# A change to a kernel

A Trainium2 kernel in raw Bass for eight cores. Each change is traced through the code before it is run; then its result is given, and at the end why.

## The inputs

From the reference program:

~~~python
D_MODEL = 1024
BATCH = 1
SEQ = 512
DEPTH = 1
PLE_DIM = 256
GRID_W = 64
ATTN_HEAD_DIM = 64
ATTN_HEADS = (D_MODEL // 2) // ATTN_HEAD_DIM
ATTN_KV_HEADS = ATTN_HEADS // 4
RET_HEAD_DIM = 128
RET_HEADS = (D_MODEL // 2) // RET_HEAD_DIM
ATTN_Q_W = ATTN_HEADS * ATTN_HEAD_DIM
ATTN_KV_W = ATTN_KV_HEADS * ATTN_HEAD_DIM
RET_W = RET_HEADS * RET_HEAD_DIM
IN_SPLITS = (ATTN_Q_W, ATTN_KV_W, ATTN_KV_W, RET_W, RET_W, RET_W, RET_W, D_MODEL, D_MODEL)
IN_W = ATTN_Q_W + 2 * ATTN_KV_W + 4 * RET_W + 2 * D_MODEL
D_FF = 4 * D_MODEL
Q_BLOCK = 128
RET_CHUNK = 128
ROPE_THETA = 10000.0
NORM_EPS = 1e-6
GN_EPS = 1e-5
kernel_name = "hybrid_gqa_retention_gated_encoder"
_drawn_inputs = setup_inputs
def setup_inputs(seed: int = 0) -> dict:
    key = jax.random.key(seed)
    ks = jax.random.split(key, 20)
    f32 = jnp.float32
    def w(k, shape, fan_in):
        return jax.random.normal(k, shape, f32) * (fan_in ** -0.5)
    def gain(k, shape):
        return 1.0 + 0.05 * jax.random.normal(k, shape, f32)
    gamma0 = 1.0 - 2.0 ** (-5.0 - jnp.arange(RET_HEADS, dtype=f32))
    logit0 = jnp.log(gamma0) - jnp.log1p(-gamma0)
    decay_logit = logit0[None, None, :] + 0.05 * jax.random.normal(ks[5], (DEPTH, 2, RET_HEADS), f32)
    return {
        "x": jax.random.normal(ks[0], (BATCH, SEQ, D_MODEL), f32),
        "p": jax.random.normal(ks[1], (DEPTH, BATCH, SEQ, PLE_DIM), f32),
        "mix_norm": gain(ks[2], (DEPTH, D_MODEL)),
        "w_in": w(ks[3], (DEPTH, D_MODEL, IN_W), D_MODEL),
        "attn_q_norm": gain(ks[4], (DEPTH, ATTN_HEAD_DIM)),
        "attn_k_norm": gain(ks[6], (DEPTH, ATTN_HEAD_DIM)),
        "ret_decay_logit": decay_logit,
        "ret_norm_gain": gain(ks[7], (DEPTH, RET_W)),
        "w_attn_o": w(ks[8], (DEPTH, ATTN_Q_W, D_MODEL), ATTN_Q_W),
        "w_ret_o": w(ks[9], (DEPTH, RET_W, D_MODEL), RET_W),
        "w_out": w(ks[10], (DEPTH, D_MODEL, D_MODEL), D_MODEL),
        "mlp_norm": gain(ks[11], (DEPTH, D_MODEL)),
        "w_up": w(ks[12], (DEPTH, D_MODEL, D_FF), D_MODEL),
        "w_down": w(ks[13], (DEPTH, D_FF, D_MODEL), D_FF),
        "ple_norm": gain(ks[14], (DEPTH, D_MODEL)),
        "w_ple_gate": w(ks[15], (DEPTH, D_MODEL, D_MODEL), D_MODEL),
        "w_ple": w(ks[16], (DEPTH, PLE_DIM, D_MODEL), PLE_DIM),
        "final_norm": gain(ks[17], (D_MODEL,)),
    }
def setup_inputs(seed=0):
    import zlib
    import numpy as np
    out = dict(_drawn_inputs(seed))
    spreads = {}
    factors = {'attn_q_norm': 8.0, 'attn_k_norm': 8.0, 'ret_norm_gain': 3.557, 'ple_norm': 27.29}
    for name, (base, spread) in spreads.items():
        noise = np.random.default_rng([zlib.crc32(name.encode()), seed]).standard_normal(out[name].shape)
        drawn = base * np.exp(spread * noise) if base else spread * noise
        out[name] = __import__('jax').numpy.asarray(drawn.astype(out[name].dtype))
    for name, factor in factors.items():
        out[name] = (out[name] * factor).astype(out[name].dtype)
    return out
~~~

## The kernel

This version passes the check below. Parts that the changes do not touch are left out, as marked.

~~~python
from contextlib import ExitStack
import numpy as np
import concourse.bass as bass
from concourse import mybir
ALU = mybir.AluOpType
ACT = mybir.ActivationFunctionType
AX = mybir.AxisListType
F32 = mybir.dt.float32
I32 = mybir.dt.int32
CORES = 8
P = 128
D = 1024
SEQ = 512
FF = 4 * D
C = 512
TOK = SEQ // CORES
NT = SEQ // P
KD = D // P
HD, NH, KV = 64, 8, 2
RHD, RH = 128, 4
GRID_W = 64
NORM_EPS, GN_EPS = 1e-6, 1e-5
SLAB = 1024
RING = 34
# ... lines 25 to 37 stand in the diff
S_UP0 = S_OUT + 8
S_UP1 = S_UP0 + 8
# ... lines 40 to 44 left out
S_DN3 = S_DN2 + 8
S_PG = S_DN3 + 8
# ... lines 47 to 52 stand in the diff
B_MLP, B_PLE, B_OFF = 0, 8, 16
B_IOTA = B_OFF + 4
# ... lines 55 to 64 left out
R_FIN = 0
R_RET = R_FIN + C
R_QG = R_RET + 2 * RHD
# ... lines 68 to 75 stand in the diff
    with ctx:
        sem = lambda name: ctx.enter_context(nc.semaphore(name))
# ... lines 78 to 109 stand in the diff
        o_t, ry_t = akv_room[:, 0:2 * P], akv_room[:, 2 * P:4 * P]
        ak_t = sb("attn_keys_turned", SEQ)[:, :]
        s_ga = ak_t
        q_t = sb("queries_turned", 4 * P)[:, :]
        mask_room = sb("masks", NT * RH * TOK)
        mask = mask_room[:, :].rearrange("p (t h n) -> p t h n", t=NT, h=RH)
# ... lines 116 to 118 left out
        xt = sb("x_own", C)[:, :]
        pa = sb("parameters_a", A_END)
        two = sb("half_sums", P)[:, :]
# ... lines 122 to 128 stand in the diff
        ms, work = small[:, 10:18], [small[:, 18 + 8 * n:26 + 8 * n] for n in range(5)]
        rs = small[:, 58:66]
        mx, nb, den, rden = (small[:, 66 + 4 * n:70 + 4 * n] for n in range(4))
        lt = small[:, 82:122].rearrange("p (a n) -> p a n", n=8)
        lg = small[:, 122:130]
        stats = small[:, 130:142].rearrange("p (a n) -> p a n", a=2)
# ... lines 135 to 140 stand in the diff
        off, iota = pb[:, B_OFF:B_IOTA], pb[:, B_IOTA:B_P]
        fin_g, ret_g = spread_rows[:, R_FIN:R_RET], spread_rows[:, R_RET:R_QG]
# ... lines 143 to 148 left out
        cos_ao, sin_ao = pb[:, B_OCA:B_OSA], pb[:, B_OSA:B_END]
        ps = [ctx.enter_context(nc.psum_tensor(f"bank{b}", [P, C], F32)) for b in range(8)]
# ... lines 151 to 165 stand in the diff
        s_qs, s_qn, s_rqr, s_rqn, s_qt, s_qte = (sem(n) for n in (
            "queries_scaled", "queries_rotated", "ret_queries_read", "ret_queries_rotated", "queries_turned",
            "queries_turned_copied"))
        s_sc, s_mx, s_exp, s_prob, s_pt, s_pte = (sem(n) for n in (
# ... lines 170 to 179 stand in the diff
        s_mg, s_mt, s_mte = sem("merged_ready"), sem("merged_turned"), sem("merged_turned_copied")
        s_x1, s_x1t, s_x1te = sem("mid_ready"), sem("mid_turned"), sem("mid_turned_copied")
        s_ss1, s_sum1, s_r2 = sem("mid_squares"), sem("mid_squares_summed"), sem("mid_factor")
        s_eps = sem("epsilon_column")
        s_pg_part = [sem(f"last_slab_part{j}_landed") for j in range(2)]
        s_outa, s_x3g, s_r4 = (sem(n) for n in ("out_second_half_ready", "final_x_gained", "final_factor"))
        s_relu, s_ht, s_hte = sem("hidden_relu"), sem("hidden_turned"), sem("hidden_turned_squared")
# ... lines 187 to 194 left out
        def _(sp):
            def first_load(s):
                sp.dma_start(raw[:, s, :], one_slab(s)).then_inc(s_first[s], 16)
            def group_load(s):
                if s >= RING:
                    sp.wait_ge(s_used, s - RING + GROUP)
# ... lines 201 to 207 stand in the diff
            first_load(1)
# ... lines 209 to 211 left out
            sp.dma_start(pb[:, :], par_b).then_inc(s_pb, 16)
            for s in range(4, SLABS - GROUP, GROUP):
                group_load(s)
            for s in range(SLABS - GROUP, SLABS - 1):
                sp.wait_ge(s_used, s - RING + 1)
                sp.dma_start(raw[:, s % RING, :], one_slab(s)).then_inc(s_last[s - SLABS + GROUP], 16)
            sp.wait_ge(s_used, SLABS - RING)
            for j in range(2):
                part = slice(j * C, (j + 1) * C)
                sp.dma_start(raw[:, (SLABS - 1) % RING, part], one_slab(SLABS - 1)[:, part]).then_inc(s_pg_part[j], 16)
            sp.wait_ge(s_fin, 1)
            sp.dma_start(out[:, 0:256], xt[:, 0:256]).then_inc(s_out, 16)
# ... lines 224 to 230 stand in the diff
            def landed(s):
                if s < GROUP:
                    pe.wait_ge(s_first[s], 16)
                elif s >= SLABS - GROUP:
                    pe.wait_ge(s_last[s - SLABS + GROUP], 16)
                else:
                    pe.wait_ge(s_slab[s % RING // GROUP], 16 * (s // RING + (s % RING >= GROUP)))
            def own_slab(s, bank, lhs, first, last):
                landed(s)
                for hh in range(2):
                    m = pe.matmul(ps[bank][hh * TOK:(hh + 1) * TOK, :], lhs, raw[:, s % RING, hh * C:(hh + 1) * C],
                                  start=first, stop=last)
                m.then_inc(s_used, 1)
            def turn(bank, at, src):
                return pe.transpose(ps[bank][:, at:at + P], src, ident)
            own_h = lambda k: xg[:, k, 0:TOK]
# ... lines 247 to 318 stand in the diff
                turn(7, b * P, q_n[:, b * P:(b + 1) * P])
            pe.wait_ge(s_rqn, 1)
# ... lines 321 to 328 stand in the diff
                for v in range(KV):
# ... lines 330 to 336 stand in the diff
                    m = turn(4 + n, t * P, prob[:, n, t * P:(t + 1) * P])
# ... lines 338 to 402 stand in the diff
            for a in range(2):
                m = turn(7, a * P, y_n[:, a * P:(a + 1) * P])
# ... lines 405 to 414 left out
            def eight_slabs(s0, bank, copied):
                for n in range(KD):
                    if n in (0, 4):
# ... lines 418 to 424 stand in the diff
                for n in ks:
# ... lines 426 to 492 left out
        def _(act):
            steps = 0
            def step(ins):
                nonlocal steps
                ins.then_inc(s_act, 1)
# ... lines 498 to 550 stand in the diff
                    if p0 // 32 % 2 == 0:
                        src = part[rows, 0:CORES].unsqueeze(2)
                    else:
# ... lines 554 to 568 stand in the diff
                act.wait_ge(ready, n)
                act.activation(x_sq[:, 0:src.shape[-1]], src, ACT.Square, accum_out=ss[:, col:col + 1]).then_inc(done, 1)
            square_sum(xt, s_x1, 2, 0, s_ss1)
            for f in range(4):
                act.wait_ge(s_used, S_UP[f] + 8)
# ... lines 574 to 604 left out
        def _(dve):
            steps = 0
            def step(ins):
                nonlocal steps
                ins.then_inc(s_dve, 1)
                steps += 1
            def settle():
                dve.wait_ge(s_dve, steps)
# ... lines 613 to 631 left out
            def rsqrt_of_sum(dst, total):
# ... lines 633 to 645 left out
                step(dve.tensor_scalar(c_, a_, h2, b_, ALU.mult, ALU.add))
# ... lines 647 to 681 stand in the diff
            settle()
# ... lines 683 to 695 left out
            settle()
# ... lines 697 to 704 stand in the diff
            step(dve.tensor_tensor(r_sq, r_all, r_all, ALU.mult))
            dve.wait_ge(s_pb, 16)
            dve.wait_ge(s_gains, 2)
# ... lines 708 to 767 left out
            for a, dst in enumerate((q_1, q_2)):
# ... lines 769 to 775 stand in the diff
            for h in range(RH):
# ... lines 777 to 780 left out
                if h < RH - 1:
                    step(ins)
# ... lines 783 to 788 stand in the diff
                settle()
                if n == 0:
                    dve.wait_ge(s_qt, 1)
                dve.tensor_scalar(nb[:, n:n + 1], mx[:, n:n + 1], -(HD ** -0.5), None, ALU.mult).then_inc(s_mx, 1)
            for n in range(4):
                dve.wait_ge(s_exp, n + 1)
# ... lines 795 to 834 stand in the diff
                step(dve.bn_stats(stats[:, a, :], y[:, a * P:(a + 1) * P]))
# ... lines 836 to 847 left out
            dve.tensor_tensor(y_n, y_n, gate_r, ALU.mult).then_inc(s_ry, 1)
# ... lines 849 to 855 stand in the diff
            for c in range(2):
                step(dve.tensor_tensor(s_gr[:, halves[c]], ps[5][:, halves[c]], s_gr[:, halves[c]], ALU.mult))
                settle()
                dve.tensor_tensor(mg[:, halves[c]], mg[:, halves[c]], s_gr[:, halves[c]], ALU.add).then_inc(s_mg, 1)
            def turned_halves(banks, gain, ready, done):
                for c in range(2):
                    dve.wait_ge(ready, c + 1)
                    blocks = slice(2 * c, 2 * c + 2)
# ... lines 864 to 866 left out
                    else:
                        ins = dve.tensor_tensor(turned[:, blocks, :, :], src,
                                                gain[:, blocks, :].unsqueeze(3).to_broadcast([P, 2, 2, TOK]), ALU.mult)
# ... lines 870 to 876 stand in the diff
            dve.wait_ge(s_sum1, 1)
            step(dve.tensor_scalar(ms[:, 0:1], ps[2][:, 0:1], 1.0 / D, NORM_EPS, ALU.mult, ALU.add))
            settle()
            dve.reciprocal(r2, ms[:, 0:1]).then_inc(s_r2, 1)
            dve.wait_ge(s_used, S_DN3 + 8)
# ... lines 882 to 913 left out
def token_order(c):
    own = np.arange(c * TOK, (c + 1) * TOK)
    return np.concatenate([own, np.arange(0, c * TOK), np.arange((c + 1) * TOK, SEQ)])
# ... lines 917 to 933 left out
def pack(w_in, w_attn_o, w_ret_o, w_out, w_up, w_down, w_ple_gate, w_ple):
    a, kv, r = NH * HD, KV * HD, RH * RHD
    ends = np.cumsum([0, a, kv, kv, r, r, r, r, D, D])
    aq, wk, wv, rq, rkw, rvw, rgw, ga, gr = (w_in[:, ends[n]:ends[n + 1]] for n in range(9))
    rows = lambda w: w.reshape(-1, P, w.shape[1])
    def several(w, n):
        k, width = w.shape[0] // P, w.shape[1]
        return w.reshape(k // n, n, P, width).transpose(0, 2, 1, 3).reshape(k // n, P, n * width)
# ... lines 942 to 944 left out
    w_attn_o = w_attn_o.reshape(KV, 2, 2, HD, D).transpose(1, 2, 0, 3, 4).reshape(a, D)
    turned = lambda w: rows(w)[K_ORDER]
    def last_gate(first, width, n, bank):
        w = turned(w_ple_gate).reshape(KD, P, 2, C)[:, :, :, first:first + width].reshape(KD // n, n, P, 2 * width)
        return w.transpose(0, 2, 1, 3).reshape(KD // n, P, 2 * n * width)
# ... lines 950 to 959 stand in the diff
    from concourse.bass_utils import run_bass_kernel_spmd
    a = {k: np.asarray(v) for k, v in inputs.items()}
    x, p = a["x"][0], a["p"][0, 0]
    blocks = lambda v: v.T.reshape(v.shape[1] // P, P, v.shape[0]).transpose(1, 0, 2)
# ... lines 964 to 966 left out
    slabs = pack(*(a[n][0] for n in ("w_in", "w_attn_o", "w_ret_o", "w_out", "w_up", "w_down", "w_ple_gate", "w_ple")))
    ident = np.eye(P, dtype=np.float32)
    par_a = np.concatenate([spread(a["ret_decay_logit"][0].reshape(-1)), columns(a["mix_norm"][0]), ident], axis=1)
    ret_g = a["ret_norm_gain"][0].reshape(2, 2, RHD).transpose(1, 0, 2).reshape(2, 2 * RHD)
# ... lines 971 to 973 left out
    for c in range(CORES):
        mine = slice(c * TOK, (c + 1) * TOK)
        off, iota, tables = shape_tables(c)
        par_b = np.concatenate([
# ... lines 978 to 984 stand in the diff
    out = nc.dram_tensor("out_x", [P, C], F32, kind="ExternalOutput").ap()
# ... lines 986 to 989 left out
~~~

## The check

Each version is built for the chip and then run in the instruction-level simulator with its race detector on. The run must end, and the outputs must be finite and agree with the reference within bounds. A version can fail by a data race, a semaphore race, a deadlock, NaN or inf, wrong values, a read of memory that it has not written, or a refusal by the build. The simulator fills memory that was never written with NaN and refuses most reads of bytes that still belong to an earlier tile.

## Change 1, to the kernel above

~~~diff
--- before.py
+++ after.py
@@ -25,13 +25,12 @@
 GROUP = 2
 S_AKV = 0
 S_Q = S_AKV + 2
-S_RV = S_Q + 8
-S_RG = S_RV + 4
+S_RK = S_Q + 8
+S_RG = S_RK + 4
 S_GA = S_RG + 4
-S_GR0 = S_GA + 8
-S_RK = S_GR0 + 4
-S_GR1 = S_RK + 4
-S_AO = S_GR1 + 4
+S_GR = S_GA + 8
+S_RV = S_GR + 8
+S_AO = S_RV + 4
 S_PLE = S_AO + 4
 S_RO = S_PLE + 2
 S_OUT = S_RO + 4
@@ -47,6 +46,7 @@
 SLABS = S_PG + 8
 PG_GROUPS = ((0, 256, 2, 5), (256, 128, 4, 1), (384, 128, 4, 7))
 S_UP, S_DN = (S_UP0, S_UP1, S_UP2, S_UP3), (S_DN0, S_DN1, S_DN2, S_DN3)
+Z_BANKS = ((5, 6), (7, 0))
 K_ORDER = [4 * hh + b for b in range(4) for hh in range(2)]
 A_DEC, A_MIX, A_ID = 0, 8, 16
 A_END = A_ID + P
@@ -68,8 +68,6 @@
 R_KG = R_QG + HD
 R_END = R_KG + HD
 WARM_UP = 10
-X_PARTS = (0, 2, 4, 6, 8)
-X_PART = [j for j in range(len(X_PARTS) - 1) for _ in range(X_PARTS[j], X_PARTS[j + 1])]
 RSQRT_FIT = (-1.46239252, 1.8235263, -1.13487417, 0.27374106)
 def build(nc, slabs, x_all, par_a, par_b, par_r, out):
     ctx = ExitStack()
@@ -78,32 +76,31 @@
         sb = lambda n, w, dt=F32: ctx.enter_context(nc.sbuf_tensor(n, [P, w], dt))
         raw = sb("raw_slabs", RING * SLAB)[:, :].rearrange("p (s n) -> p s n", s=RING)
         x_room = sb("x_all", KD * SEQ)[:, :]
-        xr = x_room.rearrange("p (k n) -> p k n", k=KD)
-        rk_t = x_room[:, 0:RH * SEQ].rearrange("p (h n) -> p h n", h=RH)
-        rv = x_room[:, RH * SEQ:2 * RH * SEQ].rearrange("p (t n) -> p t n", t=NT)
+        x_tok = x_room.rearrange("p (t n) -> p t n", t=NT)
+        rk_t = sb("ret_keys_turned", 2 * SEQ)[:, :].rearrange("p (h n) -> p h n", h=2)
         hid_t = x_room[:, 0:4 * C].rearrange("p (f b h n) -> p f b h n", f=4, b=4, h=2)
         g_room = sb("x_gained", KD * SEQ)
         xg = g_room[:, :].rearrange("p (k n) -> p k n", k=KD)
         mg = g_room[:, 0:C]
         turned = g_room[:, C:2 * C].rearrange("p (b h n) -> p b h n", b=4, h=2)
         room_a = sb("work_a", 4 * C)
-        sq = room_a[:, 0:3 * C].rearrange("p (b n) -> p b n", b=3)
-        sq_sum = room_a[:, 3 * C:4 * C]
         ak_1, ak_2, ak_n = room_a[:, 0:C], room_a[:, C:2 * C], room_a[:, 2 * C:3 * C]
-        rk_cos, rk_sin = room_a[:, 0:SEQ], room_a[:, SEQ:2 * SEQ]
+        z_t = room_a[:, :].rearrange("p (k n) -> p k n", k=KD)
         room_b = sb("work_b", 4 * C)
+        sq = room_b[:, :].rearrange("p (b n) -> p b n", b=2)
         q_s, q_1, q_2, q_n = (room_b[:, n * 256:(n + 1) * 256] for n in range(4))
         rq_1, rq_2, rq_n = (room_b[:, n * 256:(n + 1) * 256] for n in range(4, 7))
         prob = room_b[:, :].rearrange("p (n j) -> p n j", n=4)
+        rp_t = room_b[:, 0:2 * C].rearrange("p (t n) -> p t n", t=NT)
         relu = room_b[:, 0:2 * C].rearrange("p (b n) -> p b n", b=2)
         x_sq = room_b[:, 2 * C:3 * C]
         room_c = sb("work_c", 4 * C)
+        rk_cos, rk_sin = room_c[:, 0:SEQ], room_c[:, SEQ:2 * SEQ]
         p_t = room_c[:, :].rearrange("p (t v b n) -> p t v b n", t=NT, v=KV, b=2)
-        rp_t = room_c[:, 0:2 * C].rearrange("p (t n) -> p t n", t=NT)
-        y, y_n = (room_c[:, 2 * C + n * 256:2 * C + (n + 1) * 256] for n in range(2))
-        gate_r, sig_r = (room_a[:, 3 * C + n * 256:3 * C + (n + 1) * 256] for n in range(2))
+        y, y_n = (room_c[:, n * 256:(n + 1) * 256] for n in range(2))
         room_d = sb("work_d", 2 * C)
         rot_1, rot_2 = room_d[:, 0:C], room_d[:, C:2 * C]
+        gate_r, sig_r = (room_d[:, C + n * 256:C + (n + 1) * 256] for n in range(2))
         delta, e_1, e_2 = (room_d[:, n * 256:(n + 1) * 256] for n in range(3))
         akv_room = sb("attn_keys_values", NT * 256)
         akv = akv_room[:, :].rearrange("p (t n) -> p t n", t=NT)
@@ -122,7 +119,6 @@
         spread_rows = sb("spread_rows", R_END)[:, :]
         two_rows = room_d[0:2, :]
         pb = sb("parameters_b", B_END)
-        ones = sb("ones", P)[:, :]
         small = sb("small", 160)
         r_all, r_own, r_sq = small[:, 0:4], small[:, 4:5], small[:, 5:9]
         r_five = small[:, 0:5]
@@ -135,6 +131,7 @@
         mean_var = small[:, 142:146].rearrange("p (a n) -> p a n", a=2)
         ss = small[:, 146:152]
         r2, r3, r4 = small[:, 152:153], small[:, 153:154], small[:, 154:155]
+        x_ss = small[:, 155:159]
         warm_in = ak_t[:, 0:P]
         dec, mix_g, ident = pa[:, A_DEC:A_MIX], pa[:, A_MIX:A_ID], pa[:, A_ID:A_END]
         mlp_g, ple_g = (pb[:, b:b + 8].rearrange("p (b h) -> p b h", h=2) for b in (B_MLP, B_PLE))
@@ -151,15 +148,14 @@
         s_slab = [sem(f"slabs_landed{n}") for n in range(RING // GROUP)]
         s_first = [sem(f"first_slab{n}_landed") for n in range(GROUP)]
         s_last = [sem(f"last_slab{n}_landed") for n in range(GROUP - 1)]
-        s_x = [sem(f"x_part{j}_landed") for j in range(len(X_PARTS) - 1)]
+        s_x = [sem(f"x_tile{j}_landed") for j in range(NT)]
         s_pa, s_pb, s_pr = sem("parameters_a_landed"), sem("parameters_b_landed"), sem("rows_landed")
         s_spread, s_gains = sem("rows_spread"), sem("rows_spread_copied")
         s_used = sem("slab_used")
-        s_warm, s_ones = sem("warm_up_input"), sem("ones_made")
+        s_warm = sem("warm_up_input")
         s_dve, s_act = sem("vector_steps"), sem("scalar_steps")
-        s_xg, s_sq, s_acc, s_sum, s_r = (sem(n) for n in ("x_gained", "x_squares", "x_squares_added",
-                                                          "x_squares_summed", "rms_ready"))
-        s_xtp, s_xt = sem("own_x_turned"), sem("own_x_copied")
+        s_xtr, s_xg, s_sq, s_r = sem("x_turned"), sem("x_gained"), sem("x_squares"), sem("rms_ready")
+        s_xt = sem("own_x_copied")
         s_dexp, s_du = sem("decay_exponent"), sem("decay_exp_done")
         s_akv, s_akn, s_akt, s_akte = (sem(n) for n in ("keys_values_scaled", "keys_rotated", "keys_turned",
                                                         "keys_turned_copied"))
@@ -170,10 +166,10 @@
             "attn_scores", "attn_max", "attn_exponentials", "attn_probs", "attn_probs_turned",
             "attn_probs_turned_copied"))
         s_pv, s_ote = sem("attn_values_weighted"), sem("attn_out_copied")
-        s_rve = sem("ret_values_copied")
+        s_zm, s_z = sem("ret_sums_over_x"), sem("ret_sums_over_x_gained")
         s_mexp, s_mask = sem("mask_exponents"), sem("masks_ready")
         s_rkp, s_rkn, s_ktab = sem("ret_keys_read"), sem("ret_keys_rotated"), sem("ret_key_tables")
-        s_st, s_rp, s_y, s_ye = (sem(n) for n in ("ret_scores", "ret_probs", "ret_values_weighted", "ret_out_scaled"))
+        s_st, s_rp, s_ye = (sem(n) for n in ("ret_scores", "ret_probs", "ret_out_scaled"))
         s_rgr, s_rgs = sem("ret_gate_read"), sem("ret_gate_sigmoid")
         s_ry, s_ryt, s_ryte = sem("ret_out_ready"), sem("ret_out_turned"), sem("ret_out_turned_copied")
         s_gate, s_aom, s_ple = sem("gate_sigmoids"), sem("attn_branch_gated"), sem("embedding_copied")
@@ -201,7 +197,7 @@
                 sp.dma_start(raw[:, s % RING:s % RING + GROUP, :],
                              slabs[s // GROUP].rearrange("p (a n) -> p a n", a=GROUP)).then_inc(s_slab[s % RING // GROUP], 16)
             def x_load(j):
-                sp.dma_start(x_room[:, X_PARTS[j] * SEQ:X_PARTS[j + 1] * SEQ], x_all[j]).then_inc(s_x[j], 16)
+                sp.dma_start(x_tok[:, j, :], x_all[j]).then_inc(s_x[j], 16)
             x_load(0)
             first_load(0)
             x_load(1)
@@ -224,7 +220,6 @@
             sp.wait_ge(s_out, 32)
         @block.gpsimd
         def _(pool):
-            pool.memset(ones, 1.0).then_inc(s_ones, 1)
             pool.memset(ss[:, 5:6], D * NORM_EPS / 2).then_inc(s_eps, 1)
         @block.tensor
         def _(pe):
@@ -247,72 +242,67 @@
             pe.wait_ge(s_warm, 1)
             for _ in range(WARM_UP):
                 pe.matmul(ps[3][:, 0:P], warm_in, warm_in, start=True, stop=True)
-            for j in range(2):
+            def turn_x(t):
+                pe.wait_ge(s_x[t], 16)
+                for b in range(2):
+                    if t >= 2:
+                        pe.wait_ge(s_xg, 2 * (t - 2) + b + 1)
+                    for k in range(4 * b, 4 * b + 4):
+                        m = turn(2 * (t % 2) + b, k % 4 * P, x_tok[:, t, k * P:(k + 1) * P])
+                    m.then_inc(s_xtr, 1)
+            def attn_keys_values(t, j):
                 landed(S_AKV + j)
+                pe.wait_ge(s_xg, 2 * t + j + 1)
                 for kk in range(4):
                     k = 4 * j + kk
-                    pe.wait_ge(s_xg, k + 1)
-                    for t in range(NT):
-                        m = pe.matmul(ps[4 + t // 2][:, t % 2 * 256:t % 2 * 256 + 256], xg[:, k, t * P:(t + 1) * P],
-                                      raw[:, S_AKV + j, kk * 256:(kk + 1) * 256], start=k == 0 and t % 2 == 0,
-                                      stop=k == KD - 1 and t % 2 == 1, skip_group_check=True)
-                m.then_inc(s_used, 1)
+                    m = pe.matmul(ps[4 + t // 2][:, t % 2 * 256:t % 2 * 256 + 256], xg[:, k, t * P:(t + 1) * P],
+                                  raw[:, S_AKV + j, kk * 256:(kk + 1) * 256], start=k == 0 and t % 2 == 0,
+                                  stop=k == KD - 1 and t % 2 == 1, skip_group_check=True)
+                if t == NT - 1:
+                    m.then_inc(s_used, 1)
+            pe.wait_ge(s_pa, 16)
+            turn_x(0)
+            attn_keys_values(0, 0)
+            turn_x(1)
+            attn_keys_values(1, 0)
             pe.wait_ge(s_pr, 16)
-            pe.matmul(ps[0][:, :], two_rows[:, 0:P], two_rows[:, P:P + C], start=True, stop=True)
-            pe.matmul(ps[1][:, 0:R_END - C], two_rows[:, 0:P], two_rows[:, P + C:P + R_END], start=True, stop=True)\
+            pe.matmul(ps[6][:, :], two_rows[:, 0:P], two_rows[:, P:P + C], start=True, stop=True)
+            pe.matmul(ps[7][:, 0:R_END - C], two_rows[:, 0:P], two_rows[:, P + C:P + R_END], start=True, stop=True)\
               .then_inc(s_spread, 1)
-            pe.wait_ge(s_ones, 1)
-            pe.wait_ge(s_acc, KD - 1)
-            for t in range(NT):
-                pe.matmul(ps[7][:, t:t + 1], sq_sum[:, t * P:(t + 1) * P], ones[:, 0:1], start=True, stop=True)
-            for hh in range(2):
-                m = pe.matmul(ps[7][hh * TOK:(hh + 1) * TOK, 4:5], sq_sum[:, 0:TOK], ones[:, 0:1], start=True, stop=True)
-            m.then_inc(s_sum, 1)
-            pe.wait_ge(s_pa, 16)
-            for landed_x in s_x:
-                pe.wait_ge(landed_x, 16)
-            for k in range(KD):
-                hh = k // 4
-                m = pe.matmul(ps[3][hh * TOK:(hh + 1) * TOK, k % 4 * P:(k % 4 + 1) * P], xr[:, k, 0:TOK], ident,
-                              start=True, stop=True)
-            m.then_inc(s_xtp, 1)
+            attn_keys_values(0, 1)
+            attn_keys_values(1, 1)
+            turn_x(2)
+            turn_x(3)
+            attn_keys_values(2, 0)
+            attn_keys_values(2, 1)
+            attn_keys_values(3, 0)
+            attn_keys_values(3, 1)
+            pe.wait_ge(s_gains, 1)
             for k in range(KD):
                 own_slab(S_Q + k, 6, own_h(k), k == 0, k == KD - 1)
-            def all_rows_slab(s, j, emptied):
-                landed(s)
-                for kk in range(2):
-                    k = 2 * j + kk
-                    for t in range(NT):
-                        if k == 0:
-                            emptied(t)
-                        m = pe.matmul(ps[t][:, :], xg[:, k, t * P:(t + 1) * P], raw[:, s % RING, kk * C:(kk + 1) * C],
-                                      start=k == 0, stop=k == KD - 1)
-                m.then_inc(s_used, 1)
-            def rv_slab(j):
-                def emptied(t):
-                    if t < 2:
-                        pe.wait_ge(s_gains, t + 1)
-                    if t == 3:
-                        pe.wait_ge(s_xt, 1)
-                all_rows_slab(S_RV + j, j, emptied)
             def rk_slab(h):
                 s = S_RK + h
                 landed(s)
-                if h == 0:
-                    pe.wait_ge(s_rgr, 2)
-                elif h >= 2:
+                if h >= 2:
                     pe.wait_ge(s_rkp, h - 1)
                 for k in range(KD):
-                    m = pe.matmul(ps[(0, 7)[h % 2]][:, :], raw[:, s % RING, k * P:(k + 1) * P], xg[:, k, :], start=k == 0,
+                    m = pe.matmul(ps[2 + h % 2][:, :], raw[:, s % RING, k * P:(k + 1) * P], xg[:, k, :], start=k == 0,
                                   stop=k == KD - 1)
                 m.then_inc(s_used, 1)
-            rv_slab(0)
+            def ret_scores(h):
+                pe.wait_ge(s_rkn, h + 1)
+                for t in range(NT):
+                    at = h % 2 * 256 + t * TOK
+                    m = pe.matmul(ps[h // 2][:, at:at + TOK], rk_t[:, h % 2, t * P:(t + 1) * P],
+                                  q_t[:, 256 + h * TOK:256 + (h + 1) * TOK], start=True, stop=True)
+                m.then_inc(s_st, 1)
+            rk_slab(0)
+            pe.wait_ge(s_gains, 2)
             pe.wait_ge(s_akn, 1)
-            pe.wait_ge(s_r, 1)
             for t in range(NT):
                 m = turn(7, t * P, ak_n[:, t * P:(t + 1) * P])
             m.then_inc(s_akt, 1)
-            rv_slab(1)
+            rk_slab(1)
             pe.wait_ge(s_akte, 1)
             pe.wait_ge(s_qn, 1)
             for b in range(2):
@@ -321,8 +311,9 @@
             for b in range(2):
                 m = turn(7, (2 + b) * P, rq_n[:, b * P:(b + 1) * P])
             m.then_inc(s_qt, 1)
-            rv_slab(2)
+            rk_slab(2)
             pe.wait_ge(s_qte, 1)
+            ret_scores(0)
             pe.wait_ge(s_akv, NT)
             pe.wait_ge(s_rqr, 1)
             for b in range(2):
@@ -330,7 +321,9 @@
                     rows = slice(v * HD, (v + 1) * HD)
                     pe.matmul(ps[4 + 2 * b + v][:, :], q_t[rows, b * P:(b + 1) * P], ak_t[rows, :], start=True,
                               stop=True).then_inc(s_sc, 1)
-            rv_slab(3)
+            rk_slab(3)
+            ret_scores(1)
+            ret_scores(2)
             def turn_probs(n):
                 pe.wait_ge(s_prob, n + 1)
                 for t in range(NT):
@@ -338,65 +331,62 @@
                 m.then_inc(s_pt, 1)
             turn_probs(0)
             turn_probs(1)
-            pe.wait_ge(s_rve, 1)
+            pe.wait_ge(s_rkp, 3)
             for j in range(4):
                 s = S_RG + j
                 landed(s)
                 for kk in range(2):
                     for hh in range(2):
                         c0 = (2 * kk + hh) * 256
-                        m = pe.matmul(ps[0][hh * TOK:(hh + 1) * TOK, 0:256], own_h(2 * j + kk),
+                        m = pe.matmul(ps[2][hh * TOK:(hh + 1) * TOK, 0:256], own_h(2 * j + kk),
                                       raw[:, s % RING, c0:c0 + 256], start=j == 0 and kk == 0, stop=j == 3 and kk == 1)
                 m.then_inc(s_used, 1)
             turn_probs(2)
             turn_probs(3)
+            ret_scores(3)
             def gate_slabs(s0, bank, ks):
-                for n, k in enumerate(ks):
-                    own_slab(s0 + n, bank, own_h(k), k == 0, k == KD - 1)
-            pe.wait_ge(s_rve, 2)
-            gate_slabs(S_GA, 1, (0, 1, 2, 3))
+                for k in ks:
+                    own_slab(s0 + k, bank, own_h(k), k == 0, k == KD - 1)
+            pe.wait_ge(s_rkp, 4)
+            gate_slabs(S_GA, 3, (0, 1, 2, 3))
             pe.wait_ge(s_pte, 4)
             for t in range(NT):
                 for v in range(KV):
                     m = pe.matmul(ps[4][v * HD:(v + 1) * HD, 0:2 * P], akv[:, t, P + v * HD:P + (v + 1) * HD],
                                   p_t[:, t, v, :, :], start=t == 0, stop=t == NT - 1)
             m.then_inc(s_pv, 1)
-            gate_slabs(S_GA + 4, 1, (4, 5, 6, 7))
-            def ret_scores(h):
-                pe.wait_ge(s_rkn, h + 1)
-                if h >= 2:
-                    pe.wait_ge(s_rp, h - 1)
-                for t in range(NT):
-                    m = pe.matmul(ps[5 + h % 2][:, t * TOK:(t + 1) * TOK], rk_t[:, h, t * P:(t + 1) * P],
-                                  q_t[:, 256 + h * TOK:256 + (h + 1) * TOK], start=True, stop=True)
-                m.then_inc(s_st, 1)
-            def ret_values(a):
+            gate_slabs(S_GA, 3, (4, 5, 6, 7))
+            def sums_over_x(a):
                 pe.wait_ge(s_rp, 2 * a + 2)
-                for t in range(NT):
-                    for hh in range(2):
-                        h = 2 * a + hh
-                        m = pe.matmul(ps[4][hh * TOK:(hh + 1) * TOK, a * P:(a + 1) * P],
-                                      rp_t[:, t, h * TOK:(h + 1) * TOK], rv[:, t, h * P:(h + 1) * P], start=t == 0,
-                                      stop=t == NT - 1)
-                return m
-            pe.wait_ge(s_rve, 4)
-            gate_slabs(S_GR0, 2, (0, 1, 2, 3))
-            rk_slab(0)
-            rk_slab(1)
-            ret_scores(0)
-            rk_slab(2)
-            ret_scores(1)
-            rk_slab(3)
-            ret_scores(2)
+                for b in range(2):
+                    bank = ps[Z_BANKS[a][b]]
+                    for k in range(4 * b, 4 * b + 4):
+                        for t in range(NT):
+                            m = pe.matmul(bank[:, k % 4 * P:(k % 4 + 1) * P], x_tok[:, t, k * P:(k + 1) * P],
+                                          rp_t[:, t, a * P:(a + 1) * P], start=t == 0, stop=t == NT - 1)
+                    m.then_inc(s_zm, 1)
+            sums_over_x(0)
+            pe.wait_ge(s_rgr, 2)
+            gate_slabs(S_GR, 2, (0, 1, 2, 3))
+            sums_over_x(1)
+            gate_slabs(S_GR, 2, (4, 5, 6, 7))
+            pe.wait_ge(s_z, 4)
             pe.wait_ge(s_ote, 1)
-            ret_values(0)
-            gate_slabs(S_GR1, 2, (4, 5))
-            ret_scores(3)
-            gate_slabs(S_GR1 + 2, 2, (6,))
-            ret_values(1).then_inc(s_y, 1)
-            gate_slabs(S_GR1 + 3, 2, (7,))
+            for j in range(4):
+                s = S_RV + j
+                landed(s)
+                for kk in range(2):
+                    k = 2 * j + kk
+                    for a in range(2):
+                        for hh in range(2):
+                            h = 2 * a + hh
+                            c0 = kk * C + h * RHD
+                            m = pe.matmul(ps[4][hh * TOK:(hh + 1) * TOK, a * P:(a + 1) * P], z_t[:, k, h * TOK:(h + 1) * TOK],
+                                          raw[:, s % RING, c0:c0 + RHD], start=k == 0 and a == 0,
+                                          stop=k == KD - 1 and a == 1, skip_group_check=True)
+                m.then_inc(s_used, 1)
             for k in range(4):
-                own_slab(S_AO + k, 3, o_t[:, k * TOK:(k + 1) * TOK], k == 0, k == 3)
+                own_slab(S_AO + k, 1, o_t[:, k * TOK:(k + 1) * TOK], k == 0, k == 3)
             for k in range(2):
                 own_slab(S_PLE + k, 6, p_own[:, k, :], k == 0, k == 1)
             pe.wait_ge(s_ry, 1)
@@ -418,7 +408,6 @@
                         pe.wait_ge(copied, 1 + n // 4)
                     own_slab(s0 + n, bank, turned[:, n // 2, n % 2, :], n == 0, n == KD - 1)
             turn_halves(mg, (7, 1), s_mg, s_mt)
-            pe.wait_ge(s_rgr, 2)
             eight_slabs(S_OUT, 0, s_mte)
             turn_halves(xt, (7, 1), s_x1, s_x1t)
             def up(f, bank, ks):
@@ -498,53 +487,22 @@
                 steps += 1
             act.dma_start(pa[:, :], par_a).then_inc(s_pa, 16)
             act.dma_start(two_rows[:, 0:P + R_END], par_r).then_inc(s_pr, 16)
-            for k in range(KD):
-                act.wait_ge(s_x[X_PART[k]], 16)
-                if k >= 3:
-                    act.wait_ge(s_acc, max(1, k - 3))
-                act.activation(sq[:, k % 3, :], xr[:, k, :], ACT.Square).then_inc(s_sq, 1)
+            for t in range(NT):
+                act.wait_ge(s_x[t], 16)
+                if t >= 2:
+                    act.wait_ge(s_sq, t - 1)
+                act.activation(sq[:, t % 2, :], x_tok[:, t, :], ACT.Square, accum_out=x_ss[:, t:t + 1]).then_inc(s_sq, 1)
             act.wait_ge(s_dexp, 1)
             act.activation(lt[:, 1, :], lt[:, 0, :], ACT.Exp).then_inc(s_du, 1)
             act.wait_ge(s_spread, 1)
-            act.copy(spread_rows[:, 0:C], ps[0][:, :]).then_inc(s_gains, 1)
-            act.copy(spread_rows[:, C:R_END], ps[1][:, 0:R_END - C]).then_inc(s_gains, 1)
-            act.wait_ge(s_xtp, 1)
-            act.copy(xt, ps[3][:, :]).then_inc(s_xt, 1)
+            act.copy(spread_rows[:, 0:C], ps[6][:, :]).then_inc(s_gains, 1)
+            act.copy(spread_rows[:, C:R_END], ps[7][:, 0:R_END - C]).then_inc(s_gains, 1)
             act.wait_ge(s_r, 1)
             act.wait_ge(s_used, S_AKV + 2)
             for t in range(NT):
                 act.activation(akv[:, t, :], ps[4 + t // 2][:, t % 2 * 256:t % 2 * 256 + 256], ACT.Copy,
                                scale=r_all[:, t:t + 1]).then_inc(s_akv, 1)
-            act.wait_ge(s_used, S_Q + 8)
-            act.activation(q_s, ps[6][:, 0:256], ACT.Copy, scale=r_own).then_inc(s_qs, 1)
-            act.wait_ge(s_akt, 1)
-            act.copy(ak_t, ps[7][:, :]).then_inc(s_akte, 1)
-            act.wait_ge(s_qt, 1)
-            act.copy(q_t, ps[7][:, :]).then_inc(s_qte, 1)
-            for n in range(4):
-                act.wait_ge(s_mx, n + 1)
-                act.activation(prob[:, n, :], ps[4 + n][:, :], ACT.Exp, bias=nb[:, n:n + 1], scale=HD ** -0.5,
-                               accum_out=den[:, n:n + 1]).then_inc(s_exp, 1)
-            act.wait_ge(s_mexp, 1)
-            act.activation(mask, mask, ACT.Exp).then_inc(s_mask, 1)
-            act.wait_ge(s_used, S_RV + 4)
-            for t in range(NT):
-                act.copy(rv[:, t, :], ps[t][:, :]).then_inc(s_rve, 1)
-            def turned_probs(n):
-                act.wait_ge(s_pt, n + 1)
-                act.copy(p_t[:, :, n % 2, n // 2, :], ps[4 + n][:, :].rearrange("p (t n) -> p t n", t=NT))\
-                   .then_inc(s_pte, 1)
-            turned_probs(0)
-            turned_probs(1)
-            act.wait_ge(s_mask, 1)
-            for t in range(NT):
-                act.activation(mask[:, t, :, :], mask[:, t, :, :], ACT.Copy, scale=r_sq[:, t:t + 1]).then_inc(s_mask, 1)
-            act.wait_ge(s_used, S_RG + 4)
-            act.activation(sig_r, ps[0][:, 0:256], ACT.Sigmoid, scale=r_own).then_inc(s_rgr, 1)
-            turned_probs(2)
-            turned_probs(3)
             act.wait_ge(s_pb, 16)
-            act.wait_ge(s_akt, 1)
             for full, part in ((rk_cos, key_cos), (rk_sin, key_sin)):
                 for p0 in range(0, P, 32):
                     rows = slice(p0, p0 + 32)
@@ -554,15 +512,42 @@
                         src = part[rows, :].unsqueeze(1)
                     act.copy(full[rows, :].rearrange("p (b n) -> p b n", b=CORES),
                              src.to_broadcast([32, CORES, TOK])).then_inc(s_ktab, 1)
+            act.wait_ge(s_used, S_Q + 8)
+            act.activation(q_s, ps[6][:, 0:256], ACT.Copy, scale=r_own).then_inc(s_qs, 1)
+            act.wait_ge(s_akt, 1)
+            act.copy(ak_t, ps[7][:, :]).then_inc(s_akte, 1)
+            for hh in range(2):
+                act.copy(xt[hh * TOK:(hh + 1) * TOK, :], x_tok[0:TOK, 0, hh * C:(hh + 1) * C]).then_inc(s_xt, 1)
+            act.wait_ge(s_qt, 1)
+            act.copy(q_t, ps[7][:, :]).then_inc(s_qte, 1)
+            for n in range(4):
+                act.wait_ge(s_mx, n + 1)
+                act.activation(prob[:, n, :], ps[4 + n][:, :], ACT.Exp, bias=nb[:, n:n + 1], scale=HD ** -0.5,
+                               accum_out=den[:, n:n + 1]).then_inc(s_exp, 1)
+            act.wait_ge(s_mexp, 1)
+            act.activation(mask, mask, ACT.Exp).then_inc(s_mask, 1)
+            act.wait_ge(s_mask, 1)
+            for t in range(NT):
+                act.activation(mask[:, t, :, :], mask[:, t, :, :], ACT.Copy, scale=r_sq[:, t:t + 1]).then_inc(s_mask, 1)
+            def turned_probs(n):
+                act.wait_ge(s_pt, n + 1)
+                act.copy(p_t[:, :, n % 2, n // 2, :], ps[4 + n][:, :].rearrange("p (t n) -> p t n", t=NT))\
+                   .then_inc(s_pte, 1)
+            act.wait_ge(s_rkn, 4)
+            turned_probs(0)
+            turned_probs(1)
+            act.wait_ge(s_used, S_RG + 4)
+            act.activation(sig_r, ps[2][:, 0:256], ACT.Sigmoid, scale=r_own).then_inc(s_rgr, 1)
+            turned_probs(2)
+            turned_probs(3)
             act.wait_ge(s_pv, 1)
             act.copy(o_t, ps[4][:, 0:256]).then_inc(s_ote, 1)
             act.wait_ge(s_used, S_GA + 8)
-            act.activation(s_ga, ps[1][:, :], ACT.Sigmoid, scale=r_own).then_inc(s_gate, 1)
-            act.wait_ge(s_used, S_GR1 + 4)
+            act.activation(s_ga, ps[3][:, :], ACT.Sigmoid, scale=r_own).then_inc(s_gate, 1)
+            act.wait_ge(s_used, S_GR + 8)
             act.activation(s_gr, ps[2][:, :], ACT.Sigmoid, scale=r_own).then_inc(s_gate, 1)
             act.wait_ge(s_ryt, 1)
             act.copy(ry_t, ps[7][:, 0:256]).then_inc(s_ryte, 1)
-            act.wait_ge(s_rkn, 4)
             act.wait_ge(s_used, S_PLE + 2)
             act.copy(ple, ps[6][:, :]).then_inc(s_ple, 1)
             def square_sum(src, ready, n, col, done):
@@ -647,35 +632,19 @@
                 settle()
                 return dve.tensor_scalar(dst, c_, u, y_s, ALU.mult, ALU.add)
             dve.memset(warm_in, 0.0).then_inc(s_warm, 1)
-            def gained(k):
-                dve.wait_ge(s_x[X_PART[k]], 16)
-                dve.tensor_scalar(xg[:, k, :], xr[:, k, :], mix_g[:, k:k + 1], None, ALU.mult).then_inc(s_xg, 1)
-            def add_squares(k):
-                if k == 1:
-                    dve.wait_ge(s_sq, 1)
-                else:
-                    dve.wait_ge(s_acc, k - 1)
-                dve.wait_ge(s_sq, k + 1)
-                dve.tensor_tensor(sq_sum, sq[:, 0, :] if k == 1 else sq_sum, sq[:, k % 3, :], ALU.add).then_inc(s_acc, 1)
+            by_column = lambda b: mix_g[:, 4 * b:4 * b + 4].unsqueeze(2).to_broadcast([P, 4, P])
+            by_block = lambda bank: bank[:, :].rearrange("p (k n) -> p k n", k=4)
+            def gained(t):
+                for b in range(2):
+                    dve.wait_ge(s_xtr, 2 * t + b + 1)
+                    dve.tensor_tensor(xg[:, 4 * b:4 * b + 4, t * P:(t + 1) * P], by_block(ps[2 * (t % 2) + b]), by_column(b),
+                                      ALU.mult).then_inc(s_xg, 1)
             dve.wait_ge(s_pa, 16)
-            gained(0)
-            gained(1)
-            gained(2)
-            add_squares(1)
-            gained(3)
-            add_squares(2)
-            gained(4)
-            add_squares(3)
-            gained(5)
-            add_squares(4)
-            gained(6)
-            add_squares(5)
-            gained(7)
             step(dve.tensor_scalar(lt[:, 2, :], dec, -1.0, None, ALU.mult))
             settle()
             dve.tensor_tensor(lt[:, 0, :], dec, lt[:, 2, :], ALU.min).then_inc(s_dexp, 1)
-            add_squares(6)
-            add_squares(7)
+            for t in range(NT):
+                gained(t)
             dve.wait_ge(s_du, 1)
             u_, w_, s_, q_ = lt[:, 1, :], lt[:, 2, :], lt[:, 3, :], lt[:, 4, :]
             step(dve.tensor_scalar(w_, u_, 2.0, None, ALU.add))
@@ -697,8 +666,11 @@
             step(dve.scalar_tensor_tensor(lg, q_, -2.0, w_, ALU.mult, ALU.add))
             settle()
             step(dve.tensor_scalar(lg[:, 4:8], lg[:, 4:8], -1.0, None, ALU.mult))
-            dve.wait_ge(s_sum, 1)
-            step(dve.tensor_scalar(ms[:, 0:5], ps[7][:, 0:5], 1.0 / D, NORM_EPS, ALU.mult, ALU.add))
+            dve.wait_ge(s_sq, NT)
+            step(dve.tensor_scalar(ms[:, 0:4], x_ss, 1.0 / D, NORM_EPS, ALU.mult, ALU.add))
+            for hh in range(2):
+                step(dve.tensor_scalar(ms[hh * TOK:(hh + 1) * TOK, 4:5], x_ss[0:TOK, 0:1], 1.0 / D, NORM_EPS, ALU.mult,
+                                       ALU.add))
             settle()
             rsqrt(r_five, ms[:, 0:5]).then_inc(s_r, 1)
             dve.wait_ge(s_r, 1)
@@ -769,7 +741,26 @@
                 step(dve.tensor_tensor(parts(dst), parts(q_n), over8(q_tab[:, a, :], 4), ALU.mult))
             settle()
             rotated(q_n, q_1, q_2, 4, 32).then_inc(s_qn, 1)
+            def rotate_keys(h):
+                dve.wait_ge(s_used, S_RK + h + 1)
+                if h == 0:
+                    dve.wait_ge(s_ktab, 8)
+                else:
+                    dve.wait_ge(s_rkn, h)
+                if h == 1:
+                    dve.wait_ge(s_mexp, 1)
+                if h >= 2:
+                    dve.wait_ge(s_st, h - 1)
+                bank = ps[2 + h % 2]
+                step(dve.tensor_tensor(rot_1, bank[:, :], rk_cos, ALU.mult))
+                step(dve.tensor_tensor(rot_2[HD:P, :], bank[0:HD, :], rk_sin[0:HD, :], ALU.mult))
+                dve.tensor_tensor(rot_2[0:HD, :], bank[HD:P, :], rk_sin[HD:P, :], ALU.mult).then_inc(s_rkp, 1)
+                dve.wait_ge(s_rkp, h + 1)
+                settle()
+                dve.tensor_tensor(rk_t[:, h % 2, :], rot_1, rot_2, ALU.add).then_inc(s_rkn, 1)
+            rotate_keys(0)
             own_tile = lambda ap: ap.rearrange("p (t n) -> p t n", t=NT)
+            dve.wait_ge(s_rkn, 1)
             for t in range(NT):
                 step(dve.tensor_scalar(own_tile(delta)[:, t, :], iota, off[:, t:t + 1], None, ALU.add))
             settle()
@@ -783,6 +774,8 @@
                     settle()
                 else:
                     ins.then_inc(s_mexp, 1)
+            rotate_keys(1)
+            rotate_keys(2)
             for n in range(4):
                 dve.wait_ge(s_sc, n + 1)
                 step(dve.tensor_reduce(mx[:, n:n + 1], ps[4 + n][:, :], AX.X, ALU.max))
@@ -795,40 +788,27 @@
                 step(dve.reciprocal(rden[:, n:n + 1], den[:, n:n + 1]))
                 settle()
                 dve.tensor_scalar(prob[:, n, :], prob[:, n, :], rden[:, n:n + 1], None, ALU.mult).then_inc(s_prob, 1)
+            rotate_keys(3)
             dve.wait_ge(s_rgr, 1)
-            dve.scalar_tensor_tensor(gate_r, ps[0][:, 0:256], r_own, ret_g, ALU.mult, ALU.mult).then_inc(s_rgr, 1)
+            dve.scalar_tensor_tensor(gate_r, ps[2][:, 0:256], r_own, ret_g, ALU.mult, ALU.mult).then_inc(s_rgr, 1)
             dve.wait_ge(s_rgr, 2)
             step(dve.tensor_tensor(gate_r, gate_r, sig_r, ALU.mult))
-            def rotate_keys(h):
-                dve.wait_ge(s_used, S_RK + h + 1)
-                if h == 0:
-                    dve.wait_ge(s_ktab, 8)
-                else:
-                    dve.wait_ge(s_rkn, h)
-                bank = ps[(0, 7)[h % 2]]
-                step(dve.tensor_tensor(rot_1, bank[:, :], rk_cos, ALU.mult))
-                step(dve.tensor_tensor(rot_2[HD:P, :], bank[0:HD, :], rk_sin[0:HD, :], ALU.mult))
-                dve.tensor_tensor(rot_2[0:HD, :], bank[HD:P, :], rk_sin[HD:P, :], ALU.mult).then_inc(s_rkp, 1)
-                dve.wait_ge(s_rkp, h + 1)
-                settle()
-                dve.tensor_tensor(rk_t[:, h, :], rot_1, rot_2, ALU.add).then_inc(s_rkn, 1)
             def masked_scores(h):
-                dve.wait_ge(s_st, h + 1)
+                dve.wait_ge(s_st, h // 2 * 2 + 2)
                 if h == 0:
                     dve.wait_ge(s_mask, 1 + NT)
-                    dve.wait_ge(s_pv, 1)
+                    dve.wait_ge(s_pt, 4)
                 dve.tensor_tensor(rp_t[:, :, h * TOK:(h + 1) * TOK],
-                                  ps[5 + h % 2][:, 0:256].rearrange("p (t n) -> p t n", t=NT), mask[:, :, h, :],
-                                  ALU.mult).then_inc(s_rp, 1)
-            rotate_keys(0)
-            rotate_keys(1)
-            masked_scores(0)
-            rotate_keys(2)
-            masked_scores(1)
-            rotate_keys(3)
-            masked_scores(2)
-            masked_scores(3)
-            dve.wait_ge(s_y, 1)
+                                  ps[h // 2][:, h % 2 * 256:h % 2 * 256 + 256].rearrange("p (t n) -> p t n", t=NT),
+                                  mask[:, :, h, :], ALU.mult).then_inc(s_rp, 1)
+            for h in range(RH):
+                masked_scores(h)
+            for a in range(2):
+                for b in range(2):
+                    dve.wait_ge(s_zm, 2 * a + b + 1)
+                    dve.tensor_tensor(z_t[:, 4 * b:4 * b + 4, a * P:(a + 1) * P], by_block(ps[Z_BANKS[a][b]]), by_column(b),
+                                      ALU.mult).then_inc(s_z, 1)
+            dve.wait_ge(s_used, S_RV + 4)
             dve.tensor_scalar(y, ps[4][:, 0:256], r_own, RHD ** -0.5, ALU.mult, ALU.mult).then_inc(s_ye, 1)
             dve.wait_ge(s_ye, 1)
             for a in range(2):
@@ -849,7 +829,7 @@
             halves = (slice(0, 256), slice(256, 512))
             dve.wait_ge(s_gate, 1)
             dve.wait_ge(s_used, S_AO + 4)
-            dve.tensor_tensor(mg, ps[3][:, :], s_ga, ALU.mult).then_inc(s_aom, 1)
+            dve.tensor_tensor(mg, ps[1][:, :], s_ga, ALU.mult).then_inc(s_aom, 1)
             dve.wait_ge(s_gate, 2)
             dve.wait_ge(s_used, S_RO + 4)
             dve.wait_ge(s_aom, 1)
@@ -870,7 +850,7 @@
                     ins.then_inc(done, 1)
             turned_halves((7, 1), None, s_mt, s_mte)
             dve.wait_ge(s_used, S_OUT + 8)
-            dve.wait_ge(s_xt, 1)
+            dve.wait_ge(s_xt, 2)
             for c in range(2):
                 dve.tensor_tensor(xt[:, halves[c]], xt[:, halves[c]], ps[0][:, halves[c]], ALU.add).then_inc(s_x1, 1)
             turned_halves((7, 1), mlp_g, s_x1t, s_x1te)
@@ -950,10 +930,10 @@
     up = lambda f: turned(w_up[:, f * D:(f + 1) * D])
     down = lambda f: turned(w_down[f * D:(f + 1) * D])
     return np.concatenate([
-        several(np.concatenate([wk, wv], axis=1), 4), rows(q), several(rvw, 2),
+        several(np.concatenate([wk, wv], axis=1), 4), rows(q),
+        rkw.reshape(KD, P, RH, RHD).transpose(2, 1, 0, 3).reshape(RH, P, KD * RHD),
         several(by_half(rgw).reshape(D, r), 2), rows(ga),
-        rows(gr)[:4], rkw.reshape(KD, P, RH, RHD).transpose(2, 1, 0, 3).reshape(RH, P, KD * RHD),
-        rows(gr)[4:], rows(w_attn_o), rows(w_ple), rows(w_ret_o),
+        rows(gr), several(rvw, 2), rows(w_attn_o), rows(w_ple), rows(w_ret_o),
         turned(w_out), up(0), up(1), down(0), up(2), down(1), up(3), down(2), down(3),
         *(last_gate(*g) for g in PG_GROUPS)])
 def kernel(**inputs):
@@ -978,7 +958,7 @@
             *(columns(a[n][0])[:, K_ORDER] for n in ("mlp_norm", "ple_norm")), off, iota,
             blocks(p[mine]).reshape(P, -1), *tables], axis=1)
         in_maps.append({f"in_{k}": np.ascontiguousarray(v, dtype=np.float32) for k, v in {
-            "slabs": slabs.reshape(-1, GROUP, P, SLAB).transpose(0, 2, 1, 3).reshape(-1, P, GROUP * SLAB), "x_all": blocks(x[token_order(c)]).reshape(P, KD // 2, 2 * SEQ).transpose(1, 0, 2),
+            "slabs": slabs.reshape(-1, GROUP, P, SLAB).transpose(0, 2, 1, 3).reshape(-1, P, GROUP * SLAB), "x_all": x[token_order(c)].reshape(NT, P, D),
             "par_a": par_a, "par_b": par_b, "par_r": par_r}.items()})
     nc = bass.Bass("TRN2", target_bir_lowering=False, dynamic_dma_scratch_size=1024)
     dram = lambda n: nc.dram_tensor(f"in_{n}", in_maps[0][f"in_{n}"].shape, F32, kind="ExternalInput").ap()
~~~

### Trace

1. The diff, hunk by hunk.
- Constants: slab order becomes AKV 0, Q 2, RK 10, RG 14, GA 18, GR 26, RV 34, AO 38. `Z_BANKS` is new and `X_PARTS` is gone.
- Buffers: `x_tok` is token-major. `rk_t` gets its own 2-slot buffer. `z_t` fills `room_a`. `sq` and `rp_t` lie in `room_b`, `rk_cos`/`rk_sin` and `y`/`y_n` in `room_c`, `gate_r`/`sig_r` in `room_d`. `ones` is gone and `x_ss` is added.
- Semaphores: `s_xtr`, `s_zm`, `s_z` are new. `s_ones`, `s_acc`, `s_sum`, `s_xtp`, `s_rve`, `s_y` are removed.
- PE: x is turned on chip, keys go to banks 2/3, retention scores to 0/1, sums over x to 5, 6, 7, 0, values to 4, and attention output to 1.
- ACT: squares with `accum_out`, tables made earlier, and `xt` copied from `x_tok`.
- DVE: gains per tile, rotations interleaved, then `z_t`.
- Host: `pack` order and `x_all` layout.

2. Slabs. RK4+RG4+GA8+GR8+RV4 = 28, as before, so `S_AO` stays 38. `pack` emits kv, q, rk, rg, ga, gr, rv. PE consumes in that order, and `gate_slabs(S_GR, 2, (4, 5, 6, 7))` reads slab 26+k. RV slab 34 reuses ring slot 0 after `s_used` 2. Slabs 0 and 1 increment only at t=3, their last readers. Closed.

3. x turning. t=0 uses banks 0,1 and t=1 uses 2,3. t=2, b=0 waits `s_xg` 1, the read of bank 0. t=3, b=1 waits `s_xg` 4. `attn_keys_values(t, j)` waits 2t+j+1, the gain of blocks 4j..4j+3 of tile t. DVE issues gains in that order and waits `s_xtr` 2t+b+1. Its operands are one PSUM bank and one broadcast SBUF gain, which is legal. No cycle.

4. Do two groups in bank 4 destroy each other? Only t=0, k=0 has start. t=1, k=0 then finds columns 256:512 with clear bits and overwrites, which the Trainium skill's PSUM page gives as a working idiom. Later `(0,1)` and `(1,1)` add without start. Bank 5 does the same with t=2 before t=3. Closed.

5. Sum of squares. ACT writes `x_ss[:, t]`, columns 155..158 of 160. `sq` slot t%2 is rewritten at t=2 after `s_sq` 1. DVE waits `s_sq` 4, and fills `ms[:,4]` in both halves from rows 0:64, the own tokens first in `token_order`. `q_s` then overlays `sq`, but ACT has waited `s_r`, behind `s_sq` 4. Closed.

6. Rows: spread results go to banks 6,7. Q in bank 6 waits `s_gains` 1, and the turn into bank 7 waits `s_gains` 2. ACT reaches those copies after `s_dexp`, which DVE issues before the gains. No cycle.

7. Keys. `rk_slab(0)` overwrites bank 2 after `s_xg` 8. Slabs 2 and 3 wait `s_rkp` 1 and 2. `rotate_keys(2)` overwrites slot 0 after `s_st` 1, and `rotate_keys(3)` slot 1 after `s_st` 2. `delta` overlays `rot_1` and waits `s_rkn` 1. `rotate_keys(1)` overwrites `e_1`/`e_2` after `s_mexp` 1. `two_rows` was read before `s_gains` 2, waited on by DVE.

8. Is there a deadlock around the rotations? PE: rk0, rk1, q turns, rk2 (needs rotation 0), scores 0, attention scores, rk3 (needs rotation 1), scores 1, scores 2 (needs rotation 2). DVE: rotation 0, exponents, rotation 1, rotation 2 (needs scores 0), maxima, probabilities, rotation 3 (needs rk3 and scores 1). ACT waits `s_rkn` 4 only after all exponentials and masks, which DVE needs earlier. `s_rqn` must come before rotation 2; its line is left out, but the printed lines from the q rotation onward hold no such increment, so it lies in 708-767. No cycle.

9. Overlays. `p_t` covers `rk_cos`/`rk_sin`; ACT waits `s_rkn` 4, after their last read. `sig_r` and `gate_r` cover `rot_2`; the same wait orders `sig_r`, and `s_rgr` 1 orders `gate_r`. `rp_t` covers `prob`; DVE waits `s_pt` 4. `z_t` covers `ak_n`, read by PE before `s_akt`. `y` covers `p_t`, and `s_used` at RV+4 comes after the value products on PE, whose matmuls complete in order. `hid_t` covers `x_tok` only in the MLP.

10. Banks. RG in bank 2 waits `s_rkp` 3. GA in 3 waits `s_rkp` 4. GR in 2 waits `s_rgr` 2. Score bank 0 is read only after `s_st` 2 and bank 1 after 4, so DVE never reads a bank still being written. Sums a=0 in 5,6 follow `s_pte` 4 and `s_rp` 2. Sums a=1 in 7,0 follow `s_rp` 4. RV in 4 waits `s_ote`. AO in 1 follows `s_rp` 4. PLE in 6, the turn in 7 and OUT in 0 follow `s_z` 4, which covers the removed `s_rgr` wait. The aligned closures hold.

11. Arithmetic. z[d, h·64+i] is the sum over tokens of x[token, d]·rp[token, h, i], times the mix gain per d, then multiplied by Wv. The mask carries `r_sq`, key and value factors both, so linearity gives the old result. At k=0, a=0 each half starts its own two quadrants; a=1 meets clear bits. `c0 = kk*C + h*RHD` matches `several(rvw, 2)`.

12. `xt` comes from `x_tok[0:TOK, 0, hh*C:...]` into partitions hh·64, 64 channels, the old layout. DVE now waits `s_xt` 2. The Trainium skill does not forbid different start partitions for input and output on ACT.

13. Space. Bytes per partition: ring 139264, x and gained 32768, a/b/c 24576, d 4096, `rk_t` 4096, akv 4096, `ak_t` 2048, `q_t` 2048, mask 4096, `xt` 2048, `pa` 576, `two` 512, rows 3584, `small` 640. The sum is 224448. The limit is about 228,200, leaving about 3,700 for `pb` and anything in lines 116-118. The printed parts of `pb` before its tables take about 212 columns; the remaining widths are left out, so the total cannot be formed. Growth is 4096−512 = 3584.

14. `s_gr` and `ple` are placed in left-out lines. `ple` is written after `s_ryt`, behind every read of `gate_r`, `y_n` and `z_t`. `s_gr` after `s_used` GR+8 is behind `s_rp` 4, so a place in the mask room is safe. A place in `room_d` or `room_c` cannot be excluded from the print.

15. Weighing. No printed access is left unordered, no wait lacks its increment, and the algebra holds. The riskiest new access is `sig_r` over `rot_2`, closed by `act.wait_ge(s_rkn, 4)`. What remains is the tight space and the unseen aliases. The forecast is a pass.

Verdict before the run: it passes the check (chance of passing: 77 in 100).

### Result

The version passed the check. It also gave the right result on a Trainium2 chip.

## Why change 1 passed

A near version deadlocked:

~~~text
DeadlockException: Deadlock detected!
simulate(): machine quiescent with 5 timeline(s) still parked — deadlock:
  Core 0: DVE is stuck at I-1348 (EventSemaphore, just before kernel.py:812): ret_values_weighted (Sem167) is 0 and must be >= 1. Nothing found on this core adds to it.
  Core 0: PL is stuck at I-1484 (EventSemaphore, just after kernel.py:223): barrier_Pool_Activation_PE_DVE_SP_gather (Sem96) is 0 and must be >= 4. ACT I-1475 (Drain, just after kernel.py:588) would add 1, but comes 47 instructions after I-1035, where ACT is stuck; 3 more instructions would add to it.
[cut]
~~~

From that version to this one:

~~~diff
--- before.py
+++ after.py
@@ -170,5 +170,5 @@
         s_mexp, s_mask = sem("mask_exponents"), sem("masks_ready")
         s_rkp, s_rkn, s_ktab = sem("ret_keys_read"), sem("ret_keys_rotated"), sem("ret_key_tables")
-        s_st, s_rp, s_y, s_ye = (sem(n) for n in ("ret_scores", "ret_probs", "ret_values_weighted", "ret_out_scaled"))
+        s_st, s_rp, s_ye = (sem(n) for n in ("ret_scores", "ret_probs", "ret_out_scaled"))
         s_rgr, s_rgs = sem("ret_gate_read"), sem("ret_gate_sigmoid")
         s_ry, s_ryt, s_ryte = sem("ret_out_ready"), sem("ret_out_turned"), sem("ret_out_turned_copied")
@@ -809,5 +809,5 @@
                     dve.tensor_tensor(z_t[:, 4 * b:4 * b + 4, a * P:(a + 1) * P], by_block(ps[Z_BANKS[a][b]]), by_column(b),
                                       ALU.mult).then_inc(s_z, 1)
-            dve.wait_ge(s_y, 1)
+            dve.wait_ge(s_used, S_RV + 4)
             dve.tensor_scalar(y, ps[4][:, 0:256], r_own, RHD ** -0.5, ALU.mult, ALU.mult).then_inc(s_ye, 1)
             dve.wait_ge(s_ye, 1)
~~~

The easiest place to break was the hand-over of bank 4 from PE to DVE. The old schedule signalled it with `ret_values(1).then_inc(s_y, 1)`. The change deletes `ret_values`, and the new products over the RV slabs end only in `m.then_inc(s_used, 1)`.

DVE therefore has to wait on the count that still exists: `dve.wait_ge(s_used, S_RV + 4)`. `S_RV` is 34, so it waits for 38. PE raises `s_used` once per slab in slab order, AKV through RV, so 38 arrives with the last RV matmul. The Trainium skill states that matmuls complete in program order and that an increment attached to the matmul fires on completion, so bank 4 is final when `y` is read.

The near version kept `dve.wait_ge(s_y, 1)`. Its message says `ret_values_weighted` "is 0 and must be >= 1. Nothing found on this core adds to it". DVE stops there, and the other engines park behind it.

The deciding rule comes from the code and the message: every wait needs an increment that still exists. The two differing hunks remove the dead name and move the wait to a live count.

The trace in hindsight. The forecast was right. Step 15 ("no wait lacks its increment") names the deciding property, but only as a summary; steps 9 and 10 mention RV+4 as ordering for `y` and `s_ote` for bank 4 without tracing the removed `s_y`. One clause of step 8 is inexact: DVE needs the exponentials before rotation 3, but it waits for the masks (`dve.wait_ge(s_mask, 1 + NT)`) only in `masked_scores(0)`, after `rotate_keys(3)`. The step's conclusion stands, because ACT issues the masks before its wait for `s_rkn` 4. Recounted: 28 slabs from RK through RV, `S_AO` 38, `small` up to column 158 of 160, 224448 bytes before `pb`, about 3,700 left. Step 13's open total is settled by the build. Steps 8 and 14 leaned on left-out lines for `s_rqn`, `s_gr` and `ple`; the passing run shows no fault there in the simulator.

To carry over. When a change deletes the instruction that signalled a hand-over, search for every wait on that semaphore and check that each now waits on a count its replacement producer really raises.
